# A change to a kernel

A Trainium2 kernel in Tile. Each change is traced through the code before it is run; then its result is given, and at the end why.

## The inputs

From the reference program:

~~~python
D_MODEL = 1024
BATCH = 1
SEQ = 256
DEPTH = 1
EPS = 1e-6
MLA_HEADS = 8
MLA_NOPE = 64
MLA_ROPE = 32
MLA_V = 64
MLA_QK = MLA_NOPE + MLA_ROPE
MLA_Q_LORA = 384
MLA_KV_LORA = 256
ROPE_THETA = 10000.0
Q_BLOCK = 128
GDN_HEADS = 8
GDN_DK = 64
GDN_DV = 64
CONV_WIDTH = 4
CHUNK = 64
MLA_OUT = MLA_HEADS * MLA_V
GDN_OUT = GDN_HEADS * GDN_DV
D_MIX = MLA_OUT + GDN_OUT
IN_SIZES = (MLA_Q_LORA, MLA_KV_LORA, MLA_ROPE,
            GDN_HEADS * GDN_DK, GDN_HEADS * GDN_DK, GDN_HEADS * GDN_DV,
            GDN_HEADS * GDN_DV, GDN_HEADS, GDN_HEADS)
IN_DIM = sum(IN_SIZES)
CONV_CH = 2 * GDN_HEADS * GDN_DK + GDN_HEADS * GDN_DV
N_EXPERTS = 32
TOP_K = 4
D_EXPERT = D_MODEL
SWIGLU_ALPHA = 1.702
SWIGLU_LIMIT = 7.0
EXPERT_BLOCK = 256
kernel_name = 'hybrid_mla_gdn_moe_adaln_block'
~~~

The reference program's inputs, by name, type and shape:

~~~text
x: float32 [1, 256, 1024]
c: float32 [1, 1024]
positions: int32 [1, 256]
ada_w: float32 [1, 1024, 6144]
ada_b: float32 [1, 6144]
norm1_g: float32 [1, 1024]
w_in: float32 [1, 1024, 2736]
q_norm_g: float32 [1, 384]
w_q_b: float32 [1, 384, 768]
kv_norm_g: float32 [1, 256]
w_kv_b: float32 [1, 256, 1024]
mla_out_g: float32 [1, 512]
conv_w: float32 [1, 4, 1536]
A_log: float32 [1, 8]
dt_bias: float32 [1, 8]
gdn_norm_g: float32 [1, 64]
w_out: float32 [1, 1024, 1024]
norm2_g: float32 [1, 1024]
router_w: float32 [1, 1024, 32]
router_b: float32 [1, 32]
w_gate_up: float32 [1, 32, 1024, 2048]
b_gate_up: float32 [1, 32, 2048]
w_down: float32 [1, 32, 1024, 1024]
b_down: float32 [1, 32, 1024]
final_g: float32 [1024]
~~~

## The kernel

This version passes the check below. Parts that the changes do not touch are left out, as marked.

~~~python
import numpy as np
from contextlib import ExitStack
import concourse.bass as bass
import concourse.tile as tile
from concourse import mybir
from concourse._compat import with_exitstack
F32 = mybir.dt.float32
F32R = mybir.dt.float32r
I32 = mybir.dt.int32
AF = mybir.ActivationFunctionType
OP = mybir.AluOpType
AX = mybir.AxisListType
PSUM = bass.MemoryType.PSUM
D = 1024
T = 256
EPS = 1e-6
NE = 32
CAP = 64
BIG = 3.0e38
_COLS = {}
_n = 0
for _name, _w in (("ident", 128), ("freq", 1), ("lt", 128), ("bones", 128), ("lev16", 32), ("neg16", 32), ("id16", 256),
                  ("half16", 2), ("le64", 64), ("cmask", 128), ("rot", 128), ("leb", 128), ("tri", 128), ("iota", 64), ("iota1", 64),
                  ("krow", 32), ("kcol", 1), ("ecol", 1),
                  ("rep", 128), ("rep4", 32), ("half", 2), ("quart", 4),
                  ("passes", 32), ("thr", 3)):
    _COLS[_name] = (_n, _n + _w)
    _n += _w
NCONST = _n
def constants():
    p = np.arange(128)
    c = np.zeros((128, NCONST), np.float32)
    def put(name, a):
        lo, hi = _COLS[name]
        c[:, lo:hi] = a.reshape(128, hi - lo)
    same = (p[:, None] // 64) == (p[None, :] // 64)
    put("ident", np.eye(128))
    put("lt", same & (p[:, None] > p[None, :]))
    put("leb", same & (p[:, None] <= p[None, :]))
    put("bones", same)
    put("tri", p[:, None] < p[None, :])
    put("cmask", np.where(p[None, :] <= p[:, None], 0.0, -1e30))
    i = np.arange(64)
# ... lines 44 to 50 left out
    put("half16", (j2 // 16) == np.arange(2)[None, :])
    put("iota", np.broadcast_to(i[None, :], (128, 64)))
    put("iota1", np.broadcast_to(i[None, :] + 1, (128, 64)))
    q = np.arange(128) % 16
    put("freq", (np.float32(10000.0) ** (-(q.astype(np.float32)) / np.float32(16.0))).astype(np.float32))
    put("rot", np.where(p[None, :] % 32 < 16, -1.0 * (p[:, None] == p[None, :] + 16), 1.0 * (p[:, None] == p[None, :] - 16)))
    e = np.arange(32)
    key = -1.0 * e + (e < STATIC) * (STATIC - e) * 1e6
    put("krow", np.broadcast_to(key[None, :], (128, 32)))
    put("kcol", key[p % 32])
    put("ecol", p % 32)
    put("rep", (p[:, None] == p[None, :] % 32))
    put("rep4", j2 == i2)
    put("half", (p[:, None] // 32) == np.arange(2)[None, :])
    passes = np.array([sum(r == q for r, _ in ITEMS) for q in range(NE)], np.float32)
    put("passes", np.broadcast_to(passes[None, :], (128, 32)))
    k = np.arange(1, 4)[None, :]
# ... lines 68 to 70 left out
def layout(x, c, positions, ada_w, ada_b, norm1_g, w_in, q_norm_g, w_q_b, kv_norm_g, w_kv_b,
           mla_out_g, conv_w, A_log, dt_bias, gdn_norm_g, w_out, norm2_g, router_w, router_b,
           w_gate_up, b_gate_up, w_down, b_down, final_g):
    a = {k: np.asarray(v) for k, v in locals().items()}
    w = a["w_in"][0]
    wq = a["w_q_b"][0].reshape(384, 8, 96)
# ... lines 77 to 102 left out
    }
    return {k: np.ascontiguousarray(v) for k, v in r.items()}
class Arena:
    def __init__(self):
        self.holes = []
    def add(self, t, cols):
        self.holes.append((t, 0, cols))
    def alloc(self, n, low=False):
        fit = [h for h in self.holes if h[2] - h[1] >= n]
        if not fit:
            raise MemoryError(f"{n} of {sorted(h[1:] for h in self.holes)}")
        t, lo, hi = min(fit, key=lambda h: h[2] - h[1] if not low else h[1])
        at = lo if low else hi - n
        self.holes.remove((t, lo, hi))
        for h in ((t, lo, at), (t, at + n, hi)):
            if h[2] > h[1]:
                self.holes.append(h)
        return Buf(t, at, n)
    def free(self, *bufs):
        for b in bufs:
            t, lo, hi = b.t, b.at, b.at + b.n
            for h in list(self.holes):
                if h[0] is t and h[2] == lo:
                    lo = h[1]
                    self.holes.remove(h)
                elif h[0] is t and h[1] == hi:
                    hi = h[2]
                    self.holes.remove(h)
            self.holes.append((t, lo, hi))
    def room(self, n):
        return sum((h[2] - h[1]) // n for h in self.holes)
class Buf:
    def __init__(self, t, at, n):
        self.t, self.at, self.n = t, at, n
        self.ap = t[:, at:at + n]
    def __getitem__(self, k):
        return self.ap[k]
    def r(self, *a, **k):
        return self.ap.rearrange(*a, **k)
class Rot:
    def __init__(self, mem, n, bufs):
        self.b = [mem.alloc(n) for _ in range(bufs)]
        self.mem, self.i = mem, 0
    def __call__(self):
        self.i += 1
        return self.b[self.i % len(self.b)].ap
    def free(self):
        self.mem.free(*self.b)
ARENA = 34816
NSLOT = 6
NSMALL = 4112
STATIC = 2
GWAYS = [(0, "P"), (1, "A"), (2, "P"), (3, "A")]
ITEMS = [(r, 0) for r in (0, 1, 6, 7, 8, 9)]
_rest = [r for r in range(10, NE)]
for _r in (2, 3, 4, 5):
    ITEMS += [(_r, 0), (_r, 1)] + [(r, 0) for r in _rest[:5]]
    _rest = _rest[5:]
ITEMS += [(r, 0) for r in _rest]
def plan_chunks():
    use = []
    def add(kind, n):
        use.extend(c for c in ((kind, ITEMS[n][0], k) for k in range(8 if kind == "gu" else 4)) if c not in use)
    for n in range(len(ITEMS) + 1):
        if n < len(ITEMS):
            add("gu", n)
        if n:
            add("dn", n - 1)
    return use
@with_exitstack
def tile_hybrid_layer(ctx: ExitStack, tc: tile.TileContext, A, out: bass.AP, dbg=None, stop=None):
    nc = tc.nc
    dbg = dbg or {}
    def dump(name, t):
        if name in dbg:
            nc.gpsimd.dma_start(dbg[name], t)
    cst = ctx.enter_context(tc.tile_pool(name="cst", bufs=1))
    slots = ctx.enter_context(tc.tile_pool(name="slots", bufs=1))
    ps = ctx.enter_context(tc.tile_pool(name="ps", bufs=1, space=PSUM)).tile([128, 4096], F32, name="ps")
    mem = Arena()
    mem.add(cst.tile([128, ARENA], F32, name="arena"), ARENA)
    al, fr = mem.alloc, mem.free
    def bank(i, n=1):
        return ps[:, 512 * i:512 * (i + n)]
    class Banks:
        def __init__(self, *ids):
            self.ids, self.i = ids, 0
        def __call__(self, name=None):
            self.i += 1
            return bank(self.ids[(self.i - 1) % len(self.ids)])
    smalls = cst.tile([128, NSMALL], F32, name="smalls")
    used = [0]
    def sm(name, n):
        at = used[0]
        used[0] += n
        assert used[0] <= NSMALL
        return smalls[:, at:at + n]
    def c3(name, *shape):
        ap = sm(name, int(np.prod(shape)))
        if len(shape) == 1:
            return ap
        if len(shape) == 2:
            return ap.rearrange("p (a b) -> p a b", a=shape[0])
        return ap.rearrange("p (a b c) -> p a b c", a=shape[0], b=shape[1])
    def bcast_row(ap, n):
        return bass.AP(tensor=ap.tensor, offset=ap.offset, ap=[[0, 128], [1, n]])
    def bc(ap, *shape):
        return ap.to_broadcast([ap.shape[0]] + list(shape))
    V, S, PE, G = nc.vector, nc.scalar, nc.tensor, nc.gpsimd
    eps_t = sm("eps_t", 1)
    V.memset(eps_t, EPS)
    table = []
    def XA(*a, **k):
        if not table:
            return S.activation(*a, **k)
        with tc.issue_after(table[-1].ins):
            return S.activation(*a, **k)
    def rstd(dst, src, scale):
        XA(dst, src, AF.Ln, bias=eps_t, scale=scale)
        XA(dst, dst, AF.Exp, scale=-0.5)
    last_hi = [None]
    def f32(ap):
        return ap.bitcast(F32)
    def mm3(o, a, b, start, stop):
        PE.matmul(o, a[0], b[0], start=start, stop=False, skip_group_check=True)
        PE.matmul(o, a[0], b[1], start=False, stop=False, skip_group_check=True)
        PE.matmul(o, a[1], b[0], start=False, stop=stop, skip_group_check=True)
    def split(hi, lo, src, eng=None):
        last_hi[0] = S.activation(hi, src, AF.Copy)
        (eng or V).tensor_tensor(lo, src, f32(hi), op=OP.subtract)
    cT = sm("cT", 8)
    nc.sync.dma_start(cT, A["c"])
    posi = cst.tile([128, T], I32, name="posi")
    nc.scalar.dma_start(posi, bcast_row(A["positions"], T))
    K = cst.tile([128, NCONST], F32, name="K")
    nc.scalar.dma_start(K[:, 0:129], A["consts"][:, 0:129])
    early = sm("early", 1137)
    vec, vc, dg = early[:, 0:128], early[:, 128:241], early[:, 241:497]
    pmSs = [early[:, 497:625], early[:, 625:753]]
# ... lines 242 to 245 left out
    xt = xb.r("p (t d) -> p t d", t=2)
    for t in range(2):
        nc.sync.dma_start(xt[:, t], A["x"][t * 128:(t + 1) * 128, :])
    GR = [(0, 1), (1, 1), (2, 2), (4, 2), (6, 2)]
# ... lines 250 to 268 left out
    nc.sync.dma_start(gg, bcast_row(A["gdn_norm_g"], 64))
    def kc(name):
        lo, hi = _COLS[name]
        return K[:, lo:hi]
    ident = kc("ident")
    lt, leb, bones, tri = kc("lt"), kc("leb"), kc("bones"), kc("tri")
    cmask, le64, iota = kc("cmask"), kc("le64"), kc("iota")
    ones = sm("ones", 128)
# ... lines 277 to 283 left out
    ogc, abc = vc[:, 69:73], vc[:, 73:113]
    def sigm(dst, src):
        XA(dst, src, AF.Exp, scale=-1.0)
        XA(dst, dst, AF.Ln, bias=1.0)
        XA(dst, dst, AF.Exp, scale=-1.0)
# ... lines 289 to 301 left out
    def rotary():
        V.tensor_copy(kk, posi)
        V.tensor_scalar(ang, kk, kc("freq"), None, op0=OP.mult)
        MAGIC = 12582912.0
        V.tensor_scalar(kk, ang, 0.15915494309189535, MAGIC, op0=OP.mult, op1=OP.add)
        V.tensor_scalar(kk, kk, MAGIC, None, op0=OP.subtract)
# ... lines 308 to 336 left out
    FS = [slots.tile([128, 2048], F32R, name=f"fs{i}", tag=f"slot{i}") for i in range(NSLOT)]
# ... lines 338 to 340 left out
    def wslot():
        turn[0] += 1
        return FS[2 + turn[0] % (NSLOT - 2)]
# ... lines 344 to 406 left out
    bgu = sm("bgu", 512)
    nc.sync.dma_start(bgu, A["b_gate_up"])
    def load_vz(s, b):
        for w, a in zip(b, range(2)):
            nc.sync.dma_start(w.rearrange("p (k n) -> p k n", k=4),
                              A["w_in"][a * 512:(a + 1) * 512, 1712 + s * 512:2224 + s * 512].rearrange("(k p) n -> p k n", p=128))
        return b
# ... lines 414 to 422 left out
    def conv(ac, src, m):
        S.activation(ac, src, AF.Identity, scale=cwc[:, 3, m:m + 1])
        for s in (1, 2, 3):
            V.scalar_tensor_tensor(ac[:, s:256], src[:, 0:256 - s], cwc[:, 3 - s, m:m + 1], ac[:, s:256], op0=OP.mult, op1=OP.add)
    QNb = al(2048)
    QN = QNb.r("p (m s t) -> p m s t", m=4, s=2)
# ... lines 429 to 460 left out
    for dst, lo, sc in ((kk2, 0, -1.0), (kinv, 0, 0.5), (rq, 16, -0.5)):
        XA(dst.rearrange("p t h -> p (t h)"), ln2[:, lo:lo + 16], AF.Exp, scale=sc)
    V.tensor_scalar(rq, rq, 0.125, None, op0=OP.mult)
# ... lines 464 to 470 left out
    V.tensor_tensor(e2, e2, e1, op=OP.min)
# ... lines 472 to 474 left out
    XA(beta, bv, AF.Exp, scale=-1.0)
    V.tensor_scalar(beta, beta, 1.0, None, op0=OP.add)
    V.reciprocal(beta, beta)
    XA(e2, e2, AF.Ln, bias=1.0)
    V.scalar_tensor_tensor(e2, e1, 0.0, e2, op0=OP.max, op1=OP.add)
# ... lines 480 to 486 left out
    V.tensor_tensor(bhf, bhf, kk2, op=OP.mult)
    gha = gh.rearrange("p t q m -> p (t q m)")
    pg = lb()
# ... lines 490 to 505 left out
    def pair():
        b = al(1024)
        return b, [b[:, 0:512], b[:, 512:1024]]
    def h8(ap):
        return ap.rearrange("p (h i) -> p h i", h=8)
    def over(ap):
        return ap[:, None, :].to_broadcast([128, 8, 64])
    def along(ap, n=8):
        return ap[:, :, None].to_broadcast([ap.shape[0], n, 64])
# ... lines 515 to 519 left out
        PE.matmul(p, lt, dM[t], start=True, stop=True)
        XA(decI[t], p, AF.Exp)
        V.tensor_tensor(h8(decI[t]), h8(decI[t]), over(le64), op=OP.mult)
# ... lines 523 to 537 left out
            def m4(ap):
                return ap[:, cl].rearrange("p (m i) -> p m i", m=4)
# ... lines 540 to 546 left out
    VC = VCb.r("p (m t) -> p m t", m=4)
# ... lines 548 to 553 left out
    zw = load_vz(1, [slots.tile([128, 2048], F32, name=f"zs{i}", tag=f"slot{i}") for i in (2, 3)])
# ... lines 555 to 574 left out
    gslot = [slots.tile([128, 2048], F32, name=f"gs{i}", tag=f"slot{i}") for i in range(NSLOT - 2, NSLOT)]
    cols = c3("cols", 3, 8)
    gt1c, sh2c, G2c = cols[:, 0], cols[:, 1], cols[:, 2]
# ... lines 578 to 629 left out
    V.tensor_tensor(X0b.r(g16, g=16), MDb.r(g16, g=16), kc("neg16")[:, None, :].to_broadcast([128, 16, 32]), op=OP.mult)
    G.tensor_tensor(off.r(g16, g=16), MDb.r(g16, g=16), kc("lev16")[:, None, :].to_broadcast([128, 16, 32]), op=OP.mult)
# ... lines 632 to 646 left out
    def diag(o, a, b, t):
        for h in range(8):
            for r in range(4):
                rs, cl = slice(32 * r, 32 * r + 32), slice(256 * t + 32 * h, 256 * t + 32 * h + 32)
                PE.matmul(o[rs, 32 * h:32 * h + 32], a[rs, cl], b[rs, cl], start=True, stop=True, tile_position=(32 * r, 32 * r))
# ... lines 652 to 730 left out
    V.scalar_tensor_tensor(G2c, G2c, 1.0, n2c, op0=OP.add, op1=OP.mult)
# ... lines 732 to 737 left out
    TE = MT
# ... lines 739 to 767 left out
        V.tensor_tensor(h8(vn[t][r]), h8(pu[r]), along(bhf[r, t]), op=OP.mult)
# ... lines 769 to 797 left out
        def rope(p):
            tm = tm2()
            raw, tm = tm[:, 0:256], tm[:, 256:512]
            S.activation(raw, p[:, 0:256], AF.Copy)
            PE.matmul(p[:, 256:512], kc("rot"), raw, start=True, stop=True)
            V.tensor_mul(raw, raw, cosT)
            V.tensor_mul(tm, p[:, 256:512], sinT)
            return raw, tm
# ... lines 806 to 811 left out
        for i, eng in enumerate((V, G)):
# ... lines 813 to 861 left out
    SC = 96.0 ** -0.5
# ... lines 863 to 868 left out
    for t in range(2):
        L = 128 * (t + 1)
        for m in range(4):
# ... lines 872 to 880 left out
            for q in range(2):
                XA(s[:, q], pss[:, q], AF.Exp, bias=mx[:, q:q + 1], scale=SC, accum_out=su[:, q:q + 1])
            V.reciprocal(su, su)
            for q in range(2):
                V.tensor_scalar(s[:, q], s[:, q], su[:, q:q + 1], None, op0=OP.mult)
            p = bank(6)
            for q in range(2):
                for b in range(t + 1):
                    PE.transpose(p[:, q * L + b * 128:q * L + b * 128 + 128], s[:, q, b * 128:(b + 1) * 128], ident)
            pt = ptr()[:, 0:2 * L]
            S.activation(pt, p[:, 0:2 * L], AF.Copy)
            po = bank(7)[:, m * 128:(m + 1) * 128]
            for q in range(2):
                h = 2 * m + q
                for b in range(t + 1):
                    PE.matmul(po[q * 64:(q + 1) * 64], vt[:, b, h * 64:(h + 1) * 64], pt[:, q * L + b * 128:q * L + b * 128 + 128],
                              start=b == 0, stop=b == t, tile_position=(0, 64 * q))
            V.tensor_copy(oT[:, m, t * 128:(t + 1) * 128], po)
    pms = bank(4)[:, 0:256]
    for m in range(4):
        sq = tm2()
        S.activation(sq[:, 0:256], oT[:, m], AF.Square)
        PE.matmul(pms, ones, sq[:, 0:256], start=m == 0, stop=m == 3)
    rm = tm2()[:, 0:256]
    rstd(rm, pms, 1.0 / 512)
    for m in range(4):
        V.scalar_tensor_tensor(oT[:, m], oT[:, m], ogc[:, m:m + 1], rm, op0=OP.mult, op1=OP.mult)
        split(cH[:, m], cL[:, m], oT[:, m])
    pmx = [bank(0), bank(1), bank(2), bank(3)]
    def mix(dc):
        return pmx[dc // 2][:, (dc % 2) * 256:(dc % 2) * 256 + 256]
    wsp = {}
    for i in range(2, NSLOT):
        FS[i] = slots.tile([128, 2048], F32R, name=f"fw{i}", tag=f"slot{i}")
    for k in (4, 5, 6, 7, 0, 1, 2, 3):
# ... lines 916 to 918 left out
        if k > 3:
            for dc in range(8):
                c = slice(dc * 128, dc * 128 + 128)
                mm3(mix(dc), (wsp[k][0][:, c], wsp[k][1][:, c]), (cH[:, k], cL[:, k]), k == 4 and dc % 2 == 0, False)
    fr(*wob.values())
    x2T = xT
    pl, pq2 = bank(4), bank(5)
    for dc in range(8):
        c = slice(dc * 128, dc * 128 + 128)
        for k in range(4):
            mm3(mix(dc), (wsp[k][0][:, c], wsp[k][1][:, c]), (cH[:, k], cL[:, k]), False, k == 3)
        V.scalar_tensor_tensor(x2T[:, dc], mix(dc), gt1c[:, dc:dc + 1], x2T[:, dc], op0=OP.mult, op1=OP.add)
        sq = t2()[:, 0:256]
        S.activation(sq, x2T[:, dc], AF.Square)
        j = dc % 4
        js = slice(32 * j, 32 * j + 32)
        PE.matmul(pl[js, 0:256], rw2[:, dc], x2T[:, dc], start=dc < 4, stop=dc > 3, tile_position=(0, 32 * j))
        PE.matmul(pq2[js, 0:256], ones[:, 0:32], sq, start=dc < 4, stop=dc > 3, tile_position=(0, 32 * j))
    plS, pqS = t2()[:, 0:256], t2()[:, 0:256]
    S.activation(plS, pl[:, 0:256], AF.Copy)
    V.tensor_copy(pqS, pq2[:, 0:256])
    p = bank(6)
    for t in range(2):
        PE.matmul(p[:, 64 + t:65 + t], pqS[:, t * 128:(t + 1) * 128], kc("rep4")[:, 0:1], start=True, stop=True)
        PE.matmul(p[:, t * NE:(t + 1) * NE], plS[:, t * 128:(t + 1) * 128], kc("rep4"), start=True, stop=True)
    r2 = sm("r2", 2)
    rstd(r2, p[:, 64:66], 1.0 / D)
    lg, l2, M, W = c3("lg", 2, NE), c3("l2", 2, NE), c3("M", 2, NE), c3("W", 2, NE)
    for t in range(2):
        V.scalar_tensor_tensor(lg[:, t], p[:, t * NE:(t + 1) * NE], r2[:, t:t + 1], rb, op0=OP.mult, op1=OP.add)
    bd, gt2, g2b = early[:, 0:1024], K[:, 129:641], al(1024)
    nc.sync.dma_start(bd[NE:2 * NE], A["b_down"])
    nc.sync.dma_start(g2b.ap, bcast_row(A["gt2_b"], D))
    p = bank(7)
    for b in range(2):
        PE.matmul(p, ones, gacc[:, b * 512:(b + 1) * 512], start=True, stop=True)
        V.tensor_tensor(g2b[:, b * 512:(b + 1) * 512], g2b[:, b * 512:(b + 1) * 512], p, op=OP.add)
        G.tensor_copy(gt2[b * 64:b * 64 + 64], g2b[b * 64:b * 64 + 64, b * 512:(b + 1) * 512])
    G.tensor_tensor(bd[NE:2 * NE], bd[NE:2 * NE], g2b[NE:2 * NE], op=OP.mult)
    fr(g2b, *accs)
    sr.free()
    ptr.free()
    t2.free()
    tv.free()
    tm2.free()
    fr(XXb, zb, qhb, khb, vtb, oTb)
    for i in range(NSLOT):
        mem.add(slots.tile([128, 2048], F32, name=f"ws{i}", tag=f"slot{i}"), 2048)
    v8, nm, den = c3("v8", 2, 8), sm("nm", 2), sm("den", 2)
    for t in range(2):
        V.max(v8[:, t], lg[:, t])
        V.tensor_scalar(nm[:, t:t + 1], v8[:, t, 0:1], -1.0, None, op0=OP.mult)
        V.memset(v8[:, t, 4:8], BIG)
        V.match_replace(l2[:, t], v8[:, t], lg[:, t], -BIG)
        V.tensor_tensor(M[:, t], l2[:, t], lg[:, t], op=OP.not_equal)
        S.activation(W[:, t], lg[:, t], AF.Exp, bias=nm[:, t:t + 1])
        V.scalar_tensor_tensor(W[:, t], W[:, t], 1.0, M[:, t], op0=OP.mult, op1=OP.mult, accum_out=den[:, t:t + 1])
        V.reciprocal(den[:, t:t + 1], den[:, t:t + 1])
        V.tensor_scalar(W[:, t], W[:, t], den[:, t:t + 1], None, op0=OP.mult)
    pb = Banks(4, 5, 6, 7)
    pp, pq = pb("ppos"), bank(3)
    PE.matmul(pp[:, 0:NE], tri, M[:, 0], start=True, stop=True)
    PE.matmul(pp[:, NE:2 * NE], tri, M[:, 1], start=True, stop=False)
    PE.matmul(pp[:, NE:2 * NE], ones, M[:, 0], start=False, stop=True)
    for t in range(2):
        PE.matmul(pq[:, 0:NE], ones, M[:, t], start=t == 0, stop=t == 1)
    for t in range(2):
        PE.matmul(pq[0:NE, NE:NE + 1], M[:, t], ones[:, 0:1], start=t == 0, stop=t == 1)
    pw = c3("posw", 2, 2, NE)
    V.scalar_tensor_tensor(pw[:, :, 0], pp[:, 0:2 * NE].rearrange("p (t e) -> p t e", t=2), 1.0, M, op0=OP.add, op1=OP.mult)
    V.tensor_copy(pw[:, :, 1], W)
    px = Banks(0, 1)
    xb = al(2048)
    xt = xb.r("p (t d) -> p t d", t=2)
    for t in range(2):
        for q in range(2):
            p = px()
            for d in range(4):
                PE.transpose(p[:, d * 128:(d + 1) * 128], x2T[:, 4 * q + d, t * 128:(t + 1) * 128], ident)
            S.activation(xt[:, t, q * 512:(q + 1) * 512], p, AF.Copy)
    fr(xTb)
    dump("x2", xt)
    chunks, chunk, last = plan_chunks(), {}, {}
    for n, (r, _) in enumerate(ITEMS):
        last[r] = n
    regs = {}
    def expert(r):
        if r < STATIC:
            return slice(r, r + 1)
        if r not in regs:
            regs[r] = nc.sync.value_load(idx[0:1, r:r + 1], min_val=0, max_val=NE - 1)
        return bass.ds(regs[r], 1)
    def pump(static=False):
        while chunks and mem.room(2048) > 0 and not (static and chunks[0][1] >= STATIC):
            kind, r, k = chunks.pop(0)
            b = al(2048, low=True)
            if kind == "gu":
                nc.sync.dma_start(b.ap, A["w_gate_up"][expert(r), k * 128:(k + 1) * 128, :].rearrange("a p n -> (a p) n"))
            else:
                nc.sync.dma_start(b.r("p (a n) -> p a n", a=2),
                                  A["w_down"][expert(r), k * 256:(k + 1) * 256, :].rearrange("e (a p) n -> p (e a) n", p=128))
            chunk[kind, r, k] = b
    xgb = [al(1024) for _ in range(2)]
    ohb = K[:, 707:963]
    pwb = [al(256) for _ in range(2)]
    pwTr = Rot(mem, 256, 2)
    mt2 = Rot(mem, 512, 4)
    yr = Rot(mem, 512, 2)
    pump(static=True)
    dump("M", M)
    dump("W", W)
    if stop == 'prologue':
        for t in range(2):
            nc.sync.dma_start(out[t * 128:(t + 1) * 128, :], xt[:, t])
        return
    PW, XT, PWT, ACT, YE = {}, {}, {}, {}, {}
    CUTS = list(range(0, len(ITEMS) + 1, 2))
    def hot(eng, o, r, half, sc):
        for t in range(2):
            at = (posB if half else pos)[:, t, r:r + 1] if r >= STATIC else pw[:, t, 0, r:r + 1]
            eng.tensor_scalar(o[:, t], iota if r >= STATIC else kc("iota1"), at, sc[:, t], op0=OP.is_equal, op1=OP.mult)
    r2t = r2.rearrange("p (t a) -> p t a", t=2)
    def modulate(o, p, k):
        S.activation(o, p, AF.Identity, bias=sh2c[:, k:k + 1], scale=G2c[:, k:k + 1])
    def batch(n):
        return max(b for b, at in enumerate(CUTS) if at <= n)
    def gather(b):
        items = ITEMS[CUTS[b]:CUTS[b + 1]]
        nb = len(items)
        oh = ohb[:, 0:128 * nb].rearrange("p (t e s) -> p t e s", t=2, e=nb)
        wo = pwb[b % 2][:, 0:128 * nb].rearrange("p (t e s) -> p t e s", t=2, e=nb)
        for i, (r, half) in enumerate(items):
            hot(V, oh[:, :, i], r, half, r2t)
        for i, (r, half) in enumerate(items):
            hot(G, wo[:, :, i], r, half, (wr if r >= STATIC else W)[:, :, r:r + 1])
        PW[b] = wo
        xg = xgb[b % 2].r("p (k n) -> p k n", k=8)
        for q in range(2):
            p = pb("pgx")
            for k in range(4 * q, 4 * q + 4):
                o = p[:, k % 4 * 128:k % 4 * 128 + 128]
                for t in range(2):
                    PE.matmul(o, xt[:, t, k * 128:(k + 1) * 128], oh[:, t].rearrange("p e s -> p (e s)"), start=t == 0, stop=t == 1)
                modulate(xg[:, k], o, k)
        XT[b] = xg
    def swiglu(pgu):
        gt = mt2()
        V.tensor_scalar(gt, pgu[0], 7.0, None, op0=OP.min)
        sg = mt2()
        S.activation(sg, gt, AF.Sigmoid, scale=1.702)
        up = mt2()
        V.tensor_scalar(up, pgu[1], 7.0, -7.0, op0=OP.min, op1=OP.max)
        V.scalar_tensor_tensor(up, up, 1.0, gt, op0=OP.add, op1=OP.mult)
        V.tensor_mul(up, up, sg)
        return up
    def gate_up(n):
        b = batch(n)
        i, e = n - CUTS[b], ITEMS[n][0]
        xg = XT[b]
        pgu = [pb("pgate"), pb("pup")]
        for a in range(2):
            for h in range(2):
                j = 2 * a + h
                row = sel[:, j, e:e + 1] if e >= STATIC else ident[:, 32 * j + e:32 * j + e + 1]
                PE.matmul(pgu[a][h * 64:(h + 1) * 64, :], bc(row, 64), bgu,
                          start=True, stop=False, tile_position=(0, h * 64))
        for k in range(8):
            w = chunk["gu", e, k]
            for a in range(2):
                for h in range(2):
                    PE.matmul(pgu[a][h * 64:(h + 1) * 64, :], xg[:, k, i * CAP:(i + 1) * CAP],
                              w[:, (2 * a + h) * 512:(2 * a + h + 1) * 512], start=False, stop=k == 7,
                              tile_position=(0, h * 64))
            if n == last[e]:
                fr(w)
                pump()
        ACT[n] = swiglu(pgu)
    def transp(n):
        b = batch(n)
        i = n - CUTS[b]
        p = pb("pat")
        for k in range(4):
            PE.transpose(p[:, k * 128:(k + 1) * 128], ACT[n][:, k * 128:(k + 1) * 128], ident)
        at = mt2()
        S.activation(at, p, AF.Copy)
        ACT[n] = at
        if n % 2:
            p = pb("ppw")
            for t in range(2):
                PE.transpose(p[:, t * 128:(t + 1) * 128], PW[b][:, t, i - 1:i + 1].rearrange("p e s -> p (e s)"), ident)
            PWT[n // 2] = pwTr()
            S.activation(PWT[n // 2], p[:, 0:256], AF.Copy)
    def down(n):
        e = ITEMS[n][0]
        at = ACT[n].rearrange("p (q h s) -> p q h s", q=4, h=2)
        p = pb("pdn")
        for f in range(8):
            h, q = divmod(f, 4)
            w = chunk["dn", e, f // 2].r("p (a n) -> p a n", a=2)[:, f % 2]
            for b in range(2):
                PE.matmul(p[b * 64:(b + 1) * 64, :], at[:, q, h], w[:, b * 512:(b + 1) * 512],
                          start=f == 0, stop=f == 7, tile_position=(0, b * 64))
            if f % 2 and n == last[e]:
                fr(chunk["dn", e, f // 2])
                pump()
        if n % 2 == 0:
            YE[n // 2] = [yr(), yr()]
        for b in range(2):
            r = slice(b * 64, b * 64 + 64)
            V.tensor_mul(YE[n // 2][b][n % 2 * 64:n % 2 * 64 + 64], p[r], gt2[r])
    def scatter(m):
        for t in range(2):
            for b in range(2):
                PE.matmul(py[t][b], PWT[m][:, t * 128:(t + 1) * 128], YE[m][b], start=False, stop=False, skip_group_check=True)
    def blocks():
        mr = c3("mr", 2, NE)
        V.tensor_scalar(mr, pos, 0.0, None, op0=OP.is_ge)
        po = pb("poff")
        for t in range(2):
            PE.matmul(po[0:NE, 0:1], mr[:, t], ones[:, 0:1], start=t == 0, stop=t == 1)
        nbt, nb = sm("nbt", 3), sm("nb", 1)
        V.tensor_tensor(nbt[0:NE], po[0:NE, 0:1].to_broadcast([NE, 3]), kc("thr")[0:NE], op=OP.is_gt)
        V.tensor_reduce(nb[0:NE], nbt[0:NE], axis=AX.X, op=OP.add)
        PE.matmul(po[:, 64:64 + NE], bc(nb[0:NE], 128), tri[0:NE, 0:NE], start=True, stop=True)
        PE.matmul(po[:, 128:128 + NE], bc(nb[0:NE], 128), leb[0:NE, 0:NE], start=True, stop=True)
        bfrom, bto = sm("bfrom", NE), sm("bto", NE)
        V.tensor_copy(bfrom, po[:, 64:64 + NE])
        V.tensor_copy(bto, po[:, 128:128 + NE])
        kb, ob, slot1 = c3("kb", 2, NE), c3("ob", 2, NE), c3("slot1", 2, NE)
        V.tensor_scalar(kb, pos, 64.0, None, op0=OP.is_ge)
        for k in (128.0, 192.0):
            V.scalar_tensor_tensor(kb, pos, k, kb, op0=OP.is_ge, op1=OP.add)
        V.scalar_tensor_tensor(slot1, kb, -64.0, pos, op0=OP.mult, op1=OP.add)
        V.tensor_scalar(slot1, slot1, 1.0, None, op0=OP.add)
        V.tensor_tensor(ob, kb, kc("passes")[:, None, :].to_broadcast([128, 2, NE]), op=OP.subtract)
        V.tensor_scalar(mr, ob, 0.0, None, op0=OP.is_ge)
        V.tensor_tensor(ob, ob, bfrom[:, None, :].to_broadcast([128, 2, NE]), op=OP.add)
        V.tensor_scalar(ob, ob, 1.0, None, op0=OP.add)
        V.tensor_tensor(ob, ob, mr, op=OP.mult)
        V.tensor_scalar(ob, ob, 1.0, None, op0=OP.subtract)
        brank, boh, bexp = sm("brank", 1), sm("boh", NE), sm("bexp", 1)
        V.tensor_scalar(boh[0:16], bto[0:16], kc("ecol")[0:16], 0.0, op0=OP.is_le, op1=OP.add, accum_out=brank[0:16])
        V.tensor_scalar(boh[0:16], iota[0:16, 0:NE], brank[0:16], None, op0=OP.is_equal)
        PE.matmul(po[0:16, 192:192 + NE], bc(kc("ecol")[0:NE], 16), perm[0:NE], start=True, stop=True)
        V.tensor_tensor(boh[0:16], boh[0:16], po[0:16, 192:192 + NE], op=OP.mult)
        V.tensor_reduce(bexp[0:16], boh[0:16], axis=AX.X, op=OP.add)
        PE.matmul(po[0:1, 256:272], bexp[0:16], ident[0:16, 0:16], start=True, stop=True)
        bidx = cst.tile([1, 17], I32, name="bidx")
        V.tensor_copy(bidx[:, 0:16], po[0:1, 256:272])
        V.tensor_copy(bidx[:, 16:17], bto[0:1, NE - 1:NE])
        ctr = sm("ctr", 1)
        V.memset(ctr, 0.0)
        return bfrom, bto, ob, slot1, bidx, ctr
    NI = len(ITEMS)
    gather(0)
    krow, kcol = sm("krow", NE), sm("kcol", 1)
    V.scalar_tensor_tensor(krow, pq[:, 0:NE], 64.0, kc("krow"), op0=OP.mult, op1=OP.add)
    V.scalar_tensor_tensor(kcol[0:NE], pq[0:NE, NE:NE + 1], 64.0, kc("kcol")[0:NE], op0=OP.mult, op1=OP.add)
    junk, rank, perm = sm("junk", NE), sm("rank", 1), sm("perm", NE)
    V.tensor_scalar(junk[0:NE], krow[0:NE], kcol[0:NE], 0.0, op0=OP.is_gt, op1=OP.add, accum_out=rank[0:NE])
    V.tensor_scalar(perm[0:NE], iota[0:NE, 0:NE], rank[0:NE], None, op0=OP.is_equal)
    pi = pb("pidx")
    PE.matmul(pi[0:1, 0:NE], kc("ecol")[0:NE], perm[0:NE], start=True, stop=True)
    idx = cst.tile([1, NE], I32, name="idx")
    V.tensor_copy(idx, pi[0:1, 0:NE])
    pump()
    gate_up(0)
    pT = pb("ppwT")
    for t in range(2):
        PE.transpose(pT[0:2 * NE, t * 128:(t + 1) * 128], pw[:, t].rearrange("p a e -> p (a e)"), ident)
    pwT = sm("pwT", 256)
    V.tensor_copy(pwT[0:2 * NE], pT[0:2 * NE, 0:256])
    perm2 = sm("perm2", 2 * NE)
    pr = pb("prank")
    PE.matmul(pr[:, 128:128 + NE], kc("rep")[0:NE], perm[0:NE], start=True, stop=True)
    permr = sm("permr", NE)
    V.tensor_copy(permr, pr[:, 128:128 + NE])
    V.tensor_tensor(perm2[0:2 * NE].rearrange("p (a r) -> p a r", a=2), permr[0:2 * NE, None, :].to_broadcast([2 * NE, 2, NE]),
                    kc("half")[0:2 * NE, :, None].to_broadcast([2 * NE, 2, NE]), op=OP.mult)
    for t in range(2):
        PE.matmul(pr[:, t * 64:(t + 1) * 64], pwT[0:2 * NE, t * 128:(t + 1) * 128], perm2[0:2 * NE], start=True, stop=True)
    pos, wr = c3("pos", 2, NE), c3("wr", 2, NE)
    prv = pr[:, 0:128].rearrange("p (t a r) -> p a t r", t=2, a=2)
    V.tensor_scalar(pos, prv[:, 0], 1.0, None, op0=OP.subtract)
    V.tensor_copy(wr, prv[:, 1])
    posB = c3("posB", 2, NE)
    V.tensor_scalar(posB, pos, -float(CAP), None, op0=OP.add)
    sel = c3("sel", 4, NE)
    V.tensor_tensor(sel, permr[:, None, :].to_broadcast([128, 4, NE]), kc("quart")[:, :, None].to_broadcast([128, 4, NE]), op=OP.mult)
    py = [[bank(2 * t + b) for b in range(2)] for t in range(2)]
    for t in range(2):
        for b in range(2):
            PE.matmul(py[t][b], pwT[NE:2 * NE, t * 128:(t + 1) * 128], bd[NE:2 * NE, b * 512:(b + 1) * 512], start=True, stop=False, skip_group_check=True)
    transp(0)
    for n in range(1, NI + 1):
        if n < NI:
            if n in CUTS:
                gather(batch(n))
            gate_up(n)
        if n == 3:
            bfrom, bto, ob, slot1, bidx, ctr = blocks()
        down(n - 1)
        if n < NI:
            transp(n)
        if n % 2 == 0:
            scatter(n // 2 - 1)
    fg = al(1024)
    nc.sync.dma_start(fg.ap, bcast_row(A["final_g"], D))
    def overflow():
        wsl = [al(2048) for _ in range(12)]
        bm, bs = sm("bm", 2 * NE).rearrange("p (t e) -> p t e", t=2), sm("bs", 2)
        bw, bsel, bsel4 = sm("bw", 2), sm("bsel", 1), sm("bsel4", 4)
        br = sm("br", NE)
        oh = ohb[:, 0:128].rearrange("p (t s) -> p t s", t=2)
        pw = pwb[0][:, 0:256].rearrange("p (t a s) -> p t a s", t=2, a=2)
        xg = xgb[0][:, 0:512].rearrange("p (k s) -> p k s", k=8)
        nblocks = nc.values_load(bidx[0:1, 16:17], min_val=0, max_val=16)
        with tc.For_i(0, nblocks, 1) as it:
# ... lines 1237 to 1240 left out
            for k in range(4):
                nc.sync.dma_start(wsl[8 + k].r("p (a n) -> p a n", a=2),
                                  A["w_down"][e, k * 256:(k + 1) * 256, :].rearrange("e (a p) n -> p (e a) n", p=128))
            V.tensor_scalar(bm, ob, ctr, None, op0=OP.is_equal)
            for t in range(2):
                V.scalar_tensor_tensor(br, bm[:, t], 1.0, slot1[:, t], op0=OP.mult, op1=OP.mult, accum_out=bs[:, t:t + 1])
                V.scalar_tensor_tensor(br, bm[:, t], 1.0, wr[:, t], op0=OP.mult, op1=OP.mult, accum_out=bw[:, t:t + 1])
                V.tensor_scalar(oh[:, t], iota, 1.0, bs[:, t:t + 1], op0=OP.add, op1=OP.is_equal)
                V.tensor_scalar(pw[:, t], oh[:, t, None, :].to_broadcast([128, 2, CAP]), bw[:, t:t + 1], None, op0=OP.mult)
                V.tensor_scalar(oh[:, t], oh[:, t], r2[:, t:t + 1], None, op0=OP.mult)
            V.tensor_scalar(br, bto, ctr, None, op0=OP.is_gt)
            V.scalar_tensor_tensor(br, bfrom, ctr, br, op0=OP.is_le, op1=OP.mult)
            V.scalar_tensor_tensor(br, br, 1.0, permr, op0=OP.mult, op1=OP.mult, accum_out=bsel)
            V.tensor_scalar(bsel4, kc("quart"), bsel, None, op0=OP.mult)
            V.tensor_scalar(ctr, ctr, 1.0, None, op0=OP.add)
            p = pb("pgx")
            for k in range(8):
                for t in range(2):
                    PE.matmul(p[:, k * 64:(k + 1) * 64], xt[:, t, k * 128:(k + 1) * 128], oh[:, t], start=t == 0, stop=t == 1)
            for k in range(8):
                modulate(xg[:, k], p[:, k * 64:(k + 1) * 64], k)
            pgu = [pb("pgate"), pb("pup")]
            for a in range(2):
                for h in range(2):
                    j = 2 * a + h
                    o = pgu[a][h * 64:(h + 1) * 64, :]
                    PE.matmul(o, bc(bsel4[:, j:j + 1], 64), bgu, start=True, stop=False, tile_position=(0, h * 64))
                    for k in range(8):
                        PE.matmul(o, xg[:, k], wsl[k][:, j * 512:(j + 1) * 512], start=False, stop=k == 7,
                                  tile_position=(0, h * 64))
            up = swiglu(pgu)
            p = pb("pat")
            for k in range(4):
                PE.transpose(p[:, k * 128:(k + 1) * 128], up[:, k * 128:(k + 1) * 128], ident)
            at = mt2()
            S.activation(at, p, AF.Copy)
            at = at.rearrange("p (q h s) -> p q h s", q=4, h=2)
            p = pb("ppw")
            for t in range(2):
                PE.transpose(p[:, t * 128:(t + 1) * 128], pw[:, t].rearrange("p a s -> p (a s)"), ident)
            pt = pwTr()
            S.activation(pt, p[:, 0:256], AF.Copy)
            p = pb("pdn")
            for f in range(8):
                h, q = divmod(f, 4)
                w = wsl[8 + f // 2].r("p (a n) -> p a n", a=2)[:, f % 2]
                for b in range(2):
                    PE.matmul(p[b * 64:(b + 1) * 64, :], at[:, q, h], w[:, b * 512:(b + 1) * 512],
                              start=f == 0, stop=f == 7, tile_position=(0, b * 64))
            ye = yr()
            V.tensor_mul(ye, p, gt2)
            for t in range(2):
                for b in range(2):
                    r = slice(b * 64, b * 64 + 64)
                    PE.matmul(py[t][b], pt[r, t * 128:(t + 1) * 128], ye[r, :], start=False, stop=False, skip_group_check=True)
        fr(*wsl)
    overflow()
    ss3 = sm("ss3", 2)
    with tc.manual_schedule(engines={mybir.EngineType.Activation}):
        S.activation(ss3, ctr.to_broadcast([128, 2]), AF.Square)
        S.preload_act_table_set("natural_log_exp_and_others")
        for t in range(2):
            ot = al(1024)
            xa = xt[:, t]
            V.tensor_add(xa, xa, ps[:, 1024 * t:1024 * t + 1024])
            S.activation(ot.ap, xa, AF.Square, accum_out=ss3[:, t:t + 1])
            rstd(ss3[:, t:t + 1], ss3[:, t:t + 1], 1.0 / D)
            for b in range(2):
                bs = slice(b * 512, (b + 1) * 512)
                V.scalar_tensor_tensor(ot[:, bs], xa[:, bs], ss3[:, t:t + 1], fg[:, bs], op0=OP.mult, op1=OP.mult)
                nc.sync.dma_start(out[t * 128:(t + 1) * 128, bs], ot[:, bs])
def kernel(**inputs):
    import concourse.bacc as _bacc
    from concourse.bass_utils import run_bass_kernel_spmd as _run
    nc = _bacc.Bacc("TRN2", target_bir_lowering=False, num_devices=1)
    arrays, aps = {}, {}
    for name, a in layout(**inputs).items():
        arrays[f"in_{name}_dram"] = a
        aps[name] = nc.dram_tensor(f"in_{name}_dram", a.shape, mybir.dt.from_np(a.dtype), kind="ExternalInput").ap()
    o = nc.dram_tensor("out_0_dram", (T, D), F32, kind="ExternalOutput").ap()
# ... lines 1321 to 1325 left out
~~~

## The check

Each version is built for the chip and then run in the instruction-level simulator with its race detector on. The run must end, and the outputs must be finite and agree with the reference within bounds. A version can fail by a data race, a semaphore race, a deadlock, NaN or inf, wrong values, a read of memory that it has not written, or a refusal by the build. The simulator fills memory that was never written with NaN and refuses most reads of bytes that still belong to an earlier tile. Tile gives a tile its slot at its first write; tiles of one tag take their slots in the order in which the code first writes them, while other ready work may be reordered; a deadlock over slots is found when the kernel is built.

## Change 1, to the kernel above

~~~diff
--- before.py
+++ after.py
@@ -7,6 +7,7 @@
 F32 = mybir.dt.float32
 F32R = mybir.dt.float32r
 I32 = mybir.dt.int32
+BF16 = mybir.dt.bfloat16
 AF = mybir.ActivationFunctionType
 OP = mybir.AluOpType
 AX = mybir.AxisListType
@@ -150,7 +151,7 @@
         self.mem.free(*self.b)
 ARENA = 34816
 NSLOT = 6
-NSMALL = 4112
+NSMALL = 4062
 STATIC = 2
 GWAYS = [(0, "P"), (1, "A"), (2, "P"), (3, "A")]
 ITEMS = [(r, 0) for r in (0, 1, 6, 7, 8, 9)]
@@ -964,26 +965,33 @@
     fr(XXb, zb, qhb, khb, vtb, oTb)
     for i in range(NSLOT):
         mem.add(slots.tile([128, 2048], F32, name=f"ws{i}", tag=f"slot{i}"), 2048)
+    trib, onesb = K[:, 963:1027].bitcast(BF16), early[:, 1024:1088].bitcast(BF16)
+    Mb = early[:, 1088:1120].bitcast(BF16).rearrange("p (t e) -> p t e", t=2)
+    G.tensor_copy(trib, tri)
+    G.tensor_copy(onesb, ones)
     v8, nm, den = c3("v8", 2, 8), sm("nm", 2), sm("den", 2)
     for t in range(2):
         V.max(v8[:, t], lg[:, t])
-        V.tensor_scalar(nm[:, t:t + 1], v8[:, t, 0:1], -1.0, None, op0=OP.mult)
-        V.memset(v8[:, t, 4:8], BIG)
+    V.tensor_scalar(nm, v8[:, :, 0], -1.0, None, op0=OP.mult)
+    V.memset(v8[:, :, 4:8], BIG)
+    for t in range(2):
         V.match_replace(l2[:, t], v8[:, t], lg[:, t], -BIG)
-        V.tensor_tensor(M[:, t], l2[:, t], lg[:, t], op=OP.not_equal)
+    V.tensor_tensor(Mb, l2, lg, op=OP.not_equal)
+    pb = Banks(4, 5, 6, 7)
+    pp, pq = pb("ppos"), bank(3)
+    PE.matmul(pp[:, 0:NE], trib, Mb[:, 0], start=True, stop=True)
+    PE.matmul(pp[:, NE:2 * NE], trib, Mb[:, 1], start=True, stop=False)
+    PE.matmul(pp[:, NE:2 * NE], onesb, Mb[:, 0], start=False, stop=True)
+    V.tensor_tensor(M, l2, lg, op=OP.not_equal)
+    for t in range(2):
         S.activation(W[:, t], lg[:, t], AF.Exp, bias=nm[:, t:t + 1])
         V.scalar_tensor_tensor(W[:, t], W[:, t], 1.0, M[:, t], op0=OP.mult, op1=OP.mult, accum_out=den[:, t:t + 1])
         V.reciprocal(den[:, t:t + 1], den[:, t:t + 1])
         V.tensor_scalar(W[:, t], W[:, t], den[:, t:t + 1], None, op0=OP.mult)
-    pb = Banks(4, 5, 6, 7)
-    pp, pq = pb("ppos"), bank(3)
-    PE.matmul(pp[:, 0:NE], tri, M[:, 0], start=True, stop=True)
-    PE.matmul(pp[:, NE:2 * NE], tri, M[:, 1], start=True, stop=False)
-    PE.matmul(pp[:, NE:2 * NE], ones, M[:, 0], start=False, stop=True)
-    for t in range(2):
-        PE.matmul(pq[:, 0:NE], ones, M[:, t], start=t == 0, stop=t == 1)
-    for t in range(2):
-        PE.matmul(pq[0:NE, NE:NE + 1], M[:, t], ones[:, 0:1], start=t == 0, stop=t == 1)
+    for t in range(2):
+        PE.matmul(pq[:, 0:NE], onesb, Mb[:, t], start=t == 0, stop=t == 1)
+    for t in range(2):
+        PE.matmul(pq[0:NE, NE:NE + 1], Mb[:, t], onesb[:, 0:1], start=t == 0, stop=t == 1)
     pw = c3("posw", 2, 2, NE)
     V.scalar_tensor_tensor(pw[:, :, 0], pp[:, 0:2 * NE].rearrange("p (t e) -> p t e", t=2), 1.0, M, op0=OP.add, op1=OP.mult)
     V.tensor_copy(pw[:, :, 1], W)
@@ -1032,35 +1040,28 @@
             nc.sync.dma_start(out[t * 128:(t + 1) * 128, :], xt[:, t])
         return
     PW, XT, PWT, ACT, YE = {}, {}, {}, {}, {}
-    CUTS = list(range(0, len(ITEMS) + 1, 2))
+    oh = ohb.rearrange("p (t n) -> p t n", t=2)
     def hot(eng, o, r, half, sc):
         for t in range(2):
             at = (posB if half else pos)[:, t, r:r + 1] if r >= STATIC else pw[:, t, 0, r:r + 1]
             eng.tensor_scalar(o[:, t], iota if r >= STATIC else kc("iota1"), at, sc[:, t], op0=OP.is_equal, op1=OP.mult)
     r2t = r2.rearrange("p (t a) -> p t a", t=2)
-    def modulate(o, p, k):
-        S.activation(o, p, AF.Identity, bias=sh2c[:, k:k + 1], scale=G2c[:, k:k + 1])
-    def batch(n):
-        return max(b for b, at in enumerate(CUTS) if at <= n)
+    def places(b):
+        PW[b] = pwb[b % 2].r("p (t n) -> p t n", t=2)
+        XT[b] = xgb[b % 2].r("p (k n) -> p k n", k=8)
+        for eng, dst in ((V, oh), (G, PW[b])):
+            for i, (r, half) in enumerate(ITEMS[2 * b:2 * b + 2]):
+                hot(eng, dst[:, :, i * CAP:(i + 1) * CAP], r, half, r2t if eng is V else (wr if r >= STATIC else W)[:, :, r:r + 1])
+    def fetch(b, k, o, c):
+        for t in range(2):
+            PE.matmul(o, xt[:, t, k * 128:(k + 1) * 128], oh[:, t, c], start=t == 0, stop=t == 1)
+        S.activation(XT[b][:, k, c], o, AF.Identity, bias=sh2c[:, k:k + 1], scale=G2c[:, k:k + 1])
     def gather(b):
-        items = ITEMS[CUTS[b]:CUTS[b + 1]]
-        nb = len(items)
-        oh = ohb[:, 0:128 * nb].rearrange("p (t e s) -> p t e s", t=2, e=nb)
-        wo = pwb[b % 2][:, 0:128 * nb].rearrange("p (t e s) -> p t e s", t=2, e=nb)
-        for i, (r, half) in enumerate(items):
-            hot(V, oh[:, :, i], r, half, r2t)
-        for i, (r, half) in enumerate(items):
-            hot(G, wo[:, :, i], r, half, (wr if r >= STATIC else W)[:, :, r:r + 1])
-        PW[b] = wo
-        xg = xgb[b % 2].r("p (k n) -> p k n", k=8)
+        places(b)
         for q in range(2):
             p = pb("pgx")
             for k in range(4 * q, 4 * q + 4):
-                o = p[:, k % 4 * 128:k % 4 * 128 + 128]
-                for t in range(2):
-                    PE.matmul(o, xt[:, t, k * 128:(k + 1) * 128], oh[:, t].rearrange("p e s -> p (e s)"), start=t == 0, stop=t == 1)
-                modulate(xg[:, k], o, k)
-        XT[b] = xg
+                fetch(b, k, p[:, k % 4 * 128:k % 4 * 128 + 128], slice(0, 128))
     def swiglu(pgu):
         gt = mt2()
         V.tensor_scalar(gt, pgu[0], 7.0, None, op0=OP.min)
@@ -1071,31 +1072,25 @@
         V.scalar_tensor_tensor(up, up, 1.0, gt, op0=OP.add, op1=OP.mult)
         V.tensor_mul(up, up, sg)
         return up
-    def gate_up(n):
-        b = batch(n)
-        i, e = n - CUTS[b], ITEMS[n][0]
+    def gate_up(n, before=lambda k: None):
+        b, i, e = n // 2, n % 2, ITEMS[n][0]
         xg = XT[b]
         pgu = [pb("pgate"), pb("pup")]
-        for a in range(2):
-            for h in range(2):
-                j = 2 * a + h
-                row = sel[:, j, e:e + 1] if e >= STATIC else ident[:, 32 * j + e:32 * j + e + 1]
-                PE.matmul(pgu[a][h * 64:(h + 1) * 64, :], bc(row, 64), bgu,
-                          start=True, stop=False, tile_position=(0, h * 64))
+        def four(x, w, start, stop):
+            for j in range(4):
+                PE.matmul(pgu[j // 2][j % 2 * 64:j % 2 * 64 + 64, :], x(j), w(j), start=start, stop=stop, tile_position=(0, j % 2 * 64))
         for k in range(8):
+            before(k)
             w = chunk["gu", e, k]
-            for a in range(2):
-                for h in range(2):
-                    PE.matmul(pgu[a][h * 64:(h + 1) * 64, :], xg[:, k, i * CAP:(i + 1) * CAP],
-                              w[:, (2 * a + h) * 512:(2 * a + h + 1) * 512], start=False, stop=k == 7,
-                              tile_position=(0, h * 64))
+            four(lambda j: xg[:, k, i * CAP:(i + 1) * CAP], lambda j: w[:, j * 512:(j + 1) * 512], k == 0, k == 7)
+            if k == 3:
+                four(lambda j: bc(sel[:, j, e:e + 1] if e >= STATIC else ident[:, 32 * j + e:32 * j + e + 1], 64), lambda j: bgu, False, False)
             if n == last[e]:
                 fr(w)
                 pump()
         ACT[n] = swiglu(pgu)
     def transp(n):
-        b = batch(n)
-        i = n - CUTS[b]
+        b, i = n // 2, n % 2
         p = pb("pat")
         for k in range(4):
             PE.transpose(p[:, k * 128:(k + 1) * 128], ACT[n][:, k * 128:(k + 1) * 128], ident)
@@ -1105,7 +1100,7 @@
         if n % 2:
             p = pb("ppw")
             for t in range(2):
-                PE.transpose(p[:, t * 128:(t + 1) * 128], PW[b][:, t, i - 1:i + 1].rearrange("p e s -> p (e s)"), ident)
+                PE.transpose(p[:, t * 128:(t + 1) * 128], PW[b][:, t], ident)
             PWT[n // 2] = pwTr()
             S.activation(PWT[n // 2], p[:, 0:256], AF.Copy)
     def down(n):
@@ -1170,19 +1165,26 @@
         V.memset(ctr, 0.0)
         return bfrom, bto, ob, slot1, bidx, ctr
     NI = len(ITEMS)
-    gather(0)
+    def ranks():
+        V.scalar_tensor_tensor(krow, pq[:, 0:NE], 64.0, kc("krow"), op0=OP.mult, op1=OP.add)
+        V.scalar_tensor_tensor(kcol[0:NE], pq[0:NE, NE:NE + 1], 64.0, kc("kcol")[0:NE], op0=OP.mult, op1=OP.add)
+        V.tensor_scalar(junk[0:NE], krow[0:NE], kcol[0:NE], 0.0, op0=OP.is_gt, op1=OP.add, accum_out=rank[0:NE])
+        V.tensor_scalar(perm[0:NE], iota[0:NE, 0:NE], rank[0:NE], None, op0=OP.is_equal)
+        pi = pb("pidx")
+        PE.matmul(pi[0:1, 0:NE], kc("ecol")[0:NE], perm[0:NE], start=True, stop=True)
+        V.tensor_copy(idx, pi[0:1, 0:NE])
     krow, kcol = sm("krow", NE), sm("kcol", 1)
-    V.scalar_tensor_tensor(krow, pq[:, 0:NE], 64.0, kc("krow"), op0=OP.mult, op1=OP.add)
-    V.scalar_tensor_tensor(kcol[0:NE], pq[0:NE, NE:NE + 1], 64.0, kc("kcol")[0:NE], op0=OP.mult, op1=OP.add)
     junk, rank, perm = sm("junk", NE), sm("rank", 1), sm("perm", NE)
-    V.tensor_scalar(junk[0:NE], krow[0:NE], kcol[0:NE], 0.0, op0=OP.is_gt, op1=OP.add, accum_out=rank[0:NE])
-    V.tensor_scalar(perm[0:NE], iota[0:NE, 0:NE], rank[0:NE], None, op0=OP.is_equal)
-    pi = pb("pidx")
-    PE.matmul(pi[0:1, 0:NE], kc("ecol")[0:NE], perm[0:NE], start=True, stop=True)
     idx = cst.tile([1, NE], I32, name="idx")
-    V.tensor_copy(idx, pi[0:1, 0:NE])
-    pump()
-    gate_up(0)
+    places(0)
+    pg = [pb("pgx"), pb("pgx")]
+    def before(k):
+        fetch(0, k, pg[k % 2][:, k // 2 * 64:k // 2 * 64 + 64], slice(0, CAP))
+        if k == 1:
+            ranks()
+    gate_up(0, before)
+    for k in range(8):
+        fetch(0, k, pg[k % 2][:, 256 + k // 2 * 64:320 + k // 2 * 64], slice(CAP, 2 * CAP))
     pT = pb("ppwT")
     for t in range(2):
         PE.transpose(pT[0:2 * NE, t * 128:(t + 1) * 128], pw[:, t].rearrange("p a e -> p (a e)"), ident)
@@ -1212,8 +1214,8 @@
     transp(0)
     for n in range(1, NI + 1):
         if n < NI:
-            if n in CUTS:
-                gather(batch(n))
+            if n % 2 == 0:
+                gather(n // 2)
             gate_up(n)
         if n == 3:
             bfrom, bto, ob, slot1, bidx, ctr = blocks()
@@ -1258,7 +1260,7 @@
                 for t in range(2):
                     PE.matmul(p[:, k * 64:(k + 1) * 64], xt[:, t, k * 128:(k + 1) * 128], oh[:, t], start=t == 0, stop=t == 1)
             for k in range(8):
-                modulate(xg[:, k], p[:, k * 64:(k + 1) * 64], k)
+                S.activation(xg[:, k], p[:, k * 64:(k + 1) * 64], AF.Identity, bias=sh2c[:, k:k + 1], scale=G2c[:, k:k + 1])
             pgu = [pb("pgate"), pb("pup")]
             for a in range(2):
                 for h in range(2):
~~~

### Trace

1. Hunks in order.
- `BF16` is added.
- `NSMALL` goes from 4112 to 4062.
- Router: `trib` takes `K[:, 963:1027]`, `onesb` takes `early[:, 1024:1088]` and `Mb` takes `early[:, 1088:1120]`, all as bf16. The position and count matmuls (banks 4 and 3) read them. `nm` and the memset become single instructions, and `M` is written after `Mb`.
- `CUTS`, `batch` and `modulate` go; `places` and `fetch` come; one `oh` view lies over `ohb`.
- `gate_up` starts on k == 0 and adds its bias after k == 3.
- `transp` drops a rearrange.
- `gather(0)`, the rank computation and the explicit `pump()` are folded into `gate_up(0, before)`.
- The main loop tests `n % 2 == 0`, and the overflow inlines `modulate`.

2. Space. Do the smaller smalls fit? NCONST adds up to 1646 columns, 6584 bytes. Arena 139264, smalls 16248, posi 1024, K 6584, six slots 49152, idx 128 and bidx 68 give 212468 bytes before padding. About 208 KiB is usable per partition, so the total shrinks by 200 bytes and fits. The other side is `assert used[0] <= NSMALL`. The diff adds and removes no `sm` call, so the old total must be at most 4062. Some `sm` calls are left out, so that total cannot be formed. This stays an open residue, not a fault.

3. Who owned the borrowed bytes? Counting `_COLS`, half16 ends at 707, le64 is 707:771, cmask 771:899 and rot 899:1027. `ohb` is 707:963, so `trib` at 963:1027 is the tail of rot. Rot's printed use is in `rope`, which comes before the router. No printed line calls `kc("rot")` afterwards, and Tile orders the write after those reads. `tri` itself is 1155:1283, so the copy does not overlap its source.

`early` has 1137 columns. `bd` covers 0:1024, and the new views end at 1120. The names carved from the tail are partly left out. After the router, the printed code reads `cols`, `bgu`, `ones`, `r2`, `W`, `pw` and `bd`, and all but `bd` have their own `sm` columns. No later printed read of the tail is found.

4. Are the new operands written and legal? `trib` and `onesb` are 64 fp32 columns each, so 128 bf16, fully written by the two `G.tensor_copy` calls, SBUF to SBUF. `Mb` is 32 columns, so 64 bf16, as [128, 2, 32], fully written by `V.tensor_tensor(Mb, l2, lg, op=OP.not_equal)`. Starts 963 in `K` and 1024 and 1088 in `early` are aligned for 2-byte elements. Both operands of each matmul are bf16 and the result is fp32 in PSUM, where the Trainium skill's PSUM page has matmul output in fp32 on trn2. Zeros and ones are exact in bf16, and counts to 256 are exact in fp32. Values do not change.

5. Does batching disturb the top four? `nm` reads element 0 of each t before the memset of elements 4:8, and these are disjoint. `match_replace` still sees four maxima and four BIG entries. `M` is written before the loop over `W` multiplies by it.

6. PSUM rotation. `pp` takes bank 4, `pg` takes 5 and 6, and `gate_up(0)` takes 7 and 4. In `ranks`, `pi = pb("pidx")` therefore gets bank 5, which is still `pg[0]`. Does this destroy gathered data?
- `fetch(0, 0)` fills bank 5 columns 0:64, and its activation into `XT` is written before `ranks()`.
- `ranks()` runs at k == 1, after `fetch(0, 1)` in bank 6. `pi` overwrites row 0, columns 0:32, after that activation has read them, an order Tile keeps within a tile and bank.
- `fetch(0, 2)` uses bank 5 columns 64:128. Its `start` clears bits over the bank but leaves data, as the PSUM page says, so `pi` remains readable for `idx`. No open sum shares the bank, since each fetch pair is closed at t == 1.
- Middle trip k == 4 uses bank 5 columns 128:192; k == 7 uses bank 6 columns 192:256.
- The second half runs from 256:320 up to 448:512.

The collision of names costs ordering only. `pT` then takes bank 6 and `pr` bank 7, both after their readers in code order.

7. Accumulation in banks 7 and 4. At k == 0, j = 0 and 1 start partitions 0:64 and 64:128 of bank 7, and j = 2 and 3 do so in bank 4. These are separate quadrant pairs, each started once over 512 columns. The bias at k == 3 has start False and adds; k == 7 stops. Bank 4's `pp` was consumed by `pw` earlier. The sum is the same in another order.

8. The missing `pump()` and `idx`. At k == 0, `n == last[e]` holds (expert 0 occurs once), so `fr(w); pump()` runs before `ranks()` has written `idx`. Can it pop a dynamic expert, whose `value_load` would read unwritten bytes?
- `plan_chunks` orders 8 gu of expert 0, 8 gu of expert 1 and 4 dn of expert 0, then gu of rank 6. Chunk 21 is the first dynamic one.
- Room: 34816 + 6 * 2048 = 47104 columns. Live are xb 2048, `xgb` 2048, `pwb` 512, `pwTr` 512, `mt2` 2048 and `yr` 1024, 8192 in all. That leaves at most 38912, which is 19 slots.
- So `pump(static=True)` takes at most 19 chunks. At k == 0 one slot is freed, and the next chunk is number 20 at most, dn of expert 0, which is static.
- At k == 1, `before(1)` calls `ranks()` before the free and `pump()`, so chunk 21 reads a written `idx`.

The margin is one chunk, and it holds.

9. Does the sync queue hang? The loads for gu of expert 0 precede the pumped loads. The `value_load` waits on `idx`, which needs `pq`, DVE work and one matmul, none of which waits on a later chunk. No cycle forms.

10. Gathers. `places(0)` uses only r = 0 and 1, so `wr`, `pos` and `posB` are not evaluated. `hot` gets `dst[:, :, i * CAP:(i + 1) * CAP]` of [128, 2, 64]. `gate_up(0)` at step k reads `XT` columns 0:64, which `before(k)` filled just earlier. Columns 64:128 are filled after it and before `gate_up(1)`. n = 2 calls `gather(1)`, and the last even n below NI follows the same pairing as the old CUTS. `transp` reads `PW[b][:, t]`, 128 contiguous columns.

11. Weighing. No certain fault emerges. The riskiest new access is the `idx` read by a pump inside `gate_up(0)`, closed by `if k == 1: ranks()` together with the 19-slot bound. The residue is the smalls assert and the width-changing `bitcast`, either of which would be a build refusal. The forecast is a pass.

Verdict before the run: it passes the check (chance of passing: 80 in 100).

### Result

The version passed the check.

## Why change 1 passed

A near version read memory that it had not written, or went out of bounds:

~~~text
RuntimeError: Attempt to read data for sbuf tensor idx_2178 (id: 30) accessed memory that's uninitialized
~~~

From that version to this one:

~~~diff
--- before.py
+++ after.py
@@ -1181,5 +1181,5 @@
     def before(k):
         fetch(0, k, pg[k % 2][:, k // 2 * 64:k // 2 * 64 + 64], slice(0, CAP))
-        if k == 2:
+        if k == 1:
             ranks()
     gate_up(0, before)
~~~

The weak place is the order between the first write of `idx` and the first chunk whose address is read from it. `gate_up(0, before)` frees and calls `pump()` in every k, because `n == last[e]` holds for item 0. `plan_chunks` puts 20 static chunks first: 8 gu of expert 0, 8 gu of expert 1, 4 dn of expert 0. The 21st is rank 6, and `expert(r)` does `nc.sync.value_load(idx[0:1, r:r + 1], ...)`.

The arena has at most 47104 - 8192 = 38912 columns for chunks, which is 19 slots. `pump(static=True)` therefore loads at most 19, the pump at k == 0 reaches at most the 20th, and the one at k == 1 can reach the 21st. `if k == 1:` calls `ranks()`, and so `V.tensor_copy(idx, pi[0:1, 0:NE])`, ahead of that pump.

With `if k == 2:` the load is written before `idx` is, and the message names `idx_2178` as uninitialized. A write that comes later in the code cannot be a dependency of the read. The rule comes from the code and is borne out by the message. In the earlier kernel the `idx` copy stood before the plain `pump()` and `gate_up(0)`.

On a chip. No chip run of this version is shown, and a pass in the simulator leaves that open.

The trace in hindsight. The forecast was right. Step 8 decided it: 8192 live columns, 38912 left, 19 slots, the 20th chunk at most at k == 0, and `ranks()` before the pump of k == 1. The near version bears out the count: with `ranks()` one trip later, the pump at k == 1 met `idx` unwritten, so `ranks()` has no trip to spare. The pass settles step 2's open residue, the assert on 4062 columns and the space total, and the doubt in step 11 about the width-changing `bitcast`. Steps 2 and 3 leaned in part on left-out lines, namely the total of the `sm` calls and the names carved from the tail of `early`.

To carry over. When the write of an index tile moves into a loop that also starts prefetches, count the free slots and the static entries of the queue, and check that the write comes before the first prefetch that can read the index.
